# A change to a kernel

A Trainium2 kernel in Tile for eight cores. Each change is traced through the code before it is run; then its result is given, and at the end why.

## The inputs

From the reference program:

~~~python
D_MODEL = 1024
BATCH = 1
SEQ = 128
DEPTH = 2
DEC_BATCH = 1
DEC_SEQ = 512
PAST_LEN = 128
GRID_W = 64
FNET_GROUPS = 4
FNET_GDIM = 64
FNET_WIDTH = FNET_GROUPS * FNET_GDIM
RET_HEADS = 6
RET_DK = 64
RET_DV = 64
HG_HEADS = 6
HG_DK = 64
HG_DV = 64
RET_WIDTH = RET_HEADS * RET_DV
HG_WIDTH = HG_HEADS * HG_DV
MIX_WIDTH = FNET_WIDTH + RET_WIDTH + HG_WIDTH
IN_SIZES = (FNET_WIDTH,
            RET_HEADS * RET_DK, RET_HEADS * RET_DK, RET_WIDTH, RET_WIDTH,
            HG_HEADS * HG_DK, HG_HEADS * HG_DK, HG_HEADS * HG_DK, HG_WIDTH, HG_WIDTH)
IN_WIDTH = sum(IN_SIZES)
D_FF = -(-(8 * D_MODEL) // (3 * 256)) * 256
CHUNK = 64
ROPE_BASE = 10000.0
LN_EPS = 1e-5
N_MOD = 6
ALPHA = (2 * DEPTH) ** 0.25
BETA = (8 * DEPTH) ** -0.25
kernel_name = "hybrid_fnet_retnet_hgrn2_diffusion_step"
_drawn_inputs = setup_float32
def setup_float32(seed: int = 0) -> dict:
    key = jax.random.key(0)
    ks = jax.random.split(key, 17)
    f32 = jnp.float32
    def nrm(k, shape, s):
        return s * jax.random.normal(k, shape, f32)
    base_decay = np.log(-np.log(1.0 - 2.0 ** (-5.0 - np.arange(RET_HEADS))))
    return {
        "x_prompt": nrm(ks[0], (BATCH, SEQ, D_MODEL), 1.0),
        "x_sample": nrm(ks[1], (DEC_BATCH, DEC_SEQ, D_MODEL), 1.0),
        "c": nrm(ks[2], (DEC_BATCH, D_MODEL), 1.0),
        "state_ret": nrm(ks[3], (DEC_BATCH, DEPTH, 2, RET_HEADS, RET_DK, RET_DV), 0.5),
        "state_hgrn": nrm(ks[4], (DEC_BATCH, DEPTH, 2, HG_HEADS, HG_DK, HG_DV), 0.5),
        "c_ctx": nrm(ks[5], (D_MODEL,), 1.0),
        "w_mod": nrm(ks[6], (DEPTH, D_MODEL, N_MOD * D_MODEL), 0.5 * D_MODEL ** -0.5),
        "b_mod": nrm(ks[7], (DEPTH, N_MOD * D_MODEL), 0.02),
        "w_in": nrm(ks[8], (DEPTH, D_MODEL, IN_WIDTH), D_MODEL ** -0.5),
        "w_out": nrm(ks[9], (DEPTH, MIX_WIDTH, D_MODEL), BETA * MIX_WIDTH ** -0.5),
        "ret_log_decay": jnp.asarray(base_decay, f32) + nrm(ks[10], (DEPTH, 2, RET_HEADS), 0.05),
        "hg_lower_bound": nrm(ks[11], (2, DEPTH, HG_HEADS * HG_DK), 1.0),
        "ln_g": 1.0 + nrm(ks[12], (DEPTH, 2, D_MODEL), 0.02),
        "ln_b": nrm(ks[13], (DEPTH, 2, D_MODEL), 0.02),
        "w_gate": nrm(ks[14], (DEPTH, D_MODEL, D_FF), D_MODEL ** -0.5),
        "w_up": nrm(ks[15], (DEPTH, D_MODEL, D_FF), D_MODEL ** -0.5),
        "w_down": nrm(ks[16], (DEPTH, D_FF, D_MODEL), BETA * D_FF ** -0.5),
    }
def setup_float32(seed=0):
    import zlib
    import numpy as np
    out = dict(_drawn_inputs(seed))
    spreads = {}
    factors = {'state_ret': 7.103, 'state_hgrn': 169.257}
    for name, (base, spread) in spreads.items():
        noise = np.random.default_rng([zlib.crc32(name.encode()), seed]).standard_normal(out[name].shape)
        drawn = base * np.exp(spread * noise) if base else spread * noise
        out[name] = __import__('jax').numpy.asarray(drawn.astype(out[name].dtype))
    for name, factor in factors.items():
        out[name] = (out[name] * factor).astype(out[name].dtype)
    return out
def setup_inputs():
    return {k: jnp.asarray(v).astype(jnp.bfloat16) for k, v in setup_float32(0).items()}
~~~

## The kernel

This version passes the check below. Parts that the changes do not touch are left out, as marked.

~~~python
import numpy as np
import ml_dtypes
import concourse.bass as bass
from concourse import mybir
BF = mybir.dt.bfloat16
F32 = mybir.dt.float32
U8 = mybir.dt.uint8
AF = mybir.ActivationFunctionType
ALU = mybir.AluOpType
NBF = ml_dtypes.bfloat16
EIGHT = ("core_a", "core_b", "hbm")
ALPHA = float(4.0 ** 0.25)
EPS = 1e-5
CLAMP = -40.0
NL = 7
def input_shard_spec():
    return {
        "w_gate": (None, None, EIGHT),
        "w_up": (None, None, EIGHT),
    }
def _constants():
    c = {}
# ... lines 23 to 59 left out
    ang = np.concatenate([np.tile(inv[:, None] * (pos // 64)[None], (2, 1)), np.tile(inv[:, None] * (pos % 64)[None], (2, 1))], 0)
# ... lines 61 to 71 left out
        cp = (r % 4) * 16 + np.arange(16)
# ... lines 73 to 78 left out
def kernel(tc, ins, outs):
    nc = tc.nc
    G = [list(range(8))]
    V, S, P, PE = nc.vector, nc.scalar, nc.gpsimd, nc.tensor
    S.preload_act_table_set("natural_log_exp_and_others")
    pid = nc.sync.partition_id()
# ... lines 85 to 87 left out
    with ExitStack() as es:
        cp = es.enter_context(tc.sbuf_pool(name="const", bufs=1))
        wp = es.enter_context(tc.sbuf_pool(name="wts", bufs=1))
# ... lines 91 to 94 left out
        def raw(pool, tag, cols, name):
            return pool.tile([128, cols], BF, name=name, tag=tag)[:, :]
        def k3(a, k):
            return a.rearrange("p (k t) -> p k t", k=k)
        def dbl(name):
            return pp.tile([128, 1024], F32, name=name, tag="pp")
        def sgl(name, dt=F32):
            return sg.tile([128, 512 if dt == F32 else 1024], dt, name=name, tag="sg")
        def mm(out, lhsT, rhs, first, last):
            PE.matmul(out, lhsT, rhs, start=first, stop=last)
        sv = cp.tile([80, 128], BF, name="sv")
        nc.sync.dma_start(out=sv[0:8, :], in_=ins["c_ctx"][:].rearrange("(k p) -> k p", p=128))
        nc.sync.dma_start(out=sv[8:16, :], in_=ins["c"][0, :].rearrange("(k p) -> k p", p=128))
        nc.sync.dma_start(out=sv[16:48, :], in_=ins["ln_g"][:, :, :].rearrange("l a (k p) -> (l a k) p", p=128))
        nc.sync.dma_start(out=sv[48:80, :], in_=ins["ln_b"][:, :, :].rearrange("l a (k p) -> (l a k) p", p=128))
        svb = cp.tile([96, 128], BF, name="svb")
        def const(name, shape, dt, arr, eng=None):
            tl = cp.tile(shape, dt, name=name)
            npdt = NBF if dt == BF else np.uint8
            src = nc.inline_tensor(np.ascontiguousarray(arr.reshape(128, -1)).astype(npdt), name="ct_" + name)
            dst = tl[:] if len(shape) == 2 else tl[:].rearrange("p a b -> p (a b)") if len(shape) == 3 else tl[:].rearrange("p a b c -> p (a b c)")
            (eng or nc.sync).dma_start(out=dst, in_=src[:, :])
            return tl
        mats = const("mats", [128, 5, 128], BF, con["mats"])
        IDN, CMAT, B1, ONE, ROT = (mats[:, i, :] for i in range(5))
        xs = k3(raw(ap, "A", 5760, "xs")[:, 0:5120], 5)
        for b in range(4):
            nc.sync.dma_start(out=xs[:, b, :], in_=ins["x_sample"][0, 128 * b:128 * b + 128, :])
        nc.sync.dma_start(out=xs[:, 4, :], in_=ins["x_prompt"][0, :, :])
        wmod = [raw(wp, tg, n, f"wm_{tg}")[:, 0:6144].rearrange("p (c k n) -> p c k n", c=6, k=8) for tg, n in (("gu", 6144), ("wd", 24576))]
        def load_wm(l, chunks):
            for c in chunks:
                nc.sync.dma_start(out=wmod[l][:, c, :, :], in_=ins["w_mod"][l, :, bass.ds(pid * 128 + 1024 * c, 128)].rearrange("(k p) n -> p k n", p=128))
        load_wm(0, (0, 1))
        nc.sync.dma_start(out=svb[:], in_=ins["b_mod"][:, :].rearrange("l (k p) -> (l k) p", p=128))
        def load_win(l):
            wt = k3(raw(wp, "wt", 4096, f"wt{l}"), 8)
            wv = wp.tile([128, 8, 192], BF, name=f"wv{l}", tag="wv")
            wu = wp.tile([128, 8, 128], BF, name=f"wu{l}", tag="wu")
            W = ins["w_in"]
            off = {"rq": 256, "rk": 640, "rv": 1024, "rg": 1408, "hq": 1792, "hff": 2176, "hfb": 2560, "hi": 2944, "hg": 3328}
            def ld(dst, base):
                nc.sync.dma_start(out=dst, in_=W[l, :, bass.ds(hd * 64 + base, 64)].rearrange("(k p) n -> p k n", p=128))
            ld(wt[:, :, 256:320], off["hff"])
            ld(wt[:, :, 320:384], off["hfb"])
            ld(wt[:, :, 128:192], off["hq"])
            ld(wt[:, :, 0:64], off["rq"])
            ld(wt[:, :, 64:128], off["rk"])
            ld(wv[:, :, 0:64], off["rv"])
            ld(wv[:, :, 64:128], off["hi"])
            ld(wt[:, :, 384:448], off["rg"])
            ld(wt[:, :, 448:512], off["hg"])
            g0 = (pid // 4) * 64
            for h in range(2):
                nc.sync.dma_start(out=wu[:, :, 64 * h:64 * h + 64], in_=W[l, :, bass.ds(g0 + 128 * h, 64)].rearrange("(k p) n -> p k n", p=128))
            S.copy(wt[:, :, 192:256], wt[:, :, 128:192])
            return wt, wv, wu
        win = [load_win(0)]
        lgb = cp.tile([128, 4], BF, name="lgb")
        nc.sync.dma_start(out=lgb[:], in_=ins["ret_log_decay"][:, :, bass.ds(hd, 1)].rearrange("l a o -> o (l a)").to_broadcast([128, 4]))
        hl = cp.tile([128, 2], BF, name="hl")
        for d in range(2):
            for l in range(2):
                nc.sync.dma_start(out=hl[64 * d:64 * d + 64, l:l + 1], in_=ins["hg_lower_bound"][d, l, bass.ds(hd * 64, 64)].rearrange("(a o) -> a o", o=1))
        mfc = const("mf", [128, NL, 128], BF, con["mf"])
        mbc = const("mb", [128, NL, 128], BF, con["mb"])
# ... lines 161 to 164 left out
        wdft = cp.tile([128, 64], BF, name="wdft")
        wdd = nc.inline_tensor(con["wdft"].astype(NBF), name="ct_wdft")
        nc.sync.dma_start(out=wdft[:], in_=wdd[bass.ds(pid, 1), :, :].rearrange("o p n -> (o p) n"))
        s0 = []
        for l in range(2):
            tl = cp.tile([128, 2, 64], BF, name=f"s0_{l}")
            for d in range(2):
                nc.sync.dma_start(out=tl[64 * d:64 * d + 64, 0, :], in_=ins["state_ret"][0, l, d, bass.ds(hd, 1), :, :].rearrange("o d v -> (o d) v"))
                nc.sync.dma_start(out=tl[64 * d:64 * d + 64, 1, :], in_=ins["state_hgrn"][0, l, d, bass.ds(hd, 1), :, :].rearrange("o d v -> (o d) v"))
            s0.append(tl)
        xo = raw(ap, "hallp", 1024, "xo")[0:80, :]
        nc.sync.dma_start(out=xo[0:16, :], in_=ins["x_prompt"][0, bass.ds(pid * 16, 16), :])
        nc.sync.dma_start(out=xo[16:80, :], in_=ins["x_sample"][0, bass.ds(pid * 64, 64), :])
        d128 = const("d128", [128, 2, 128], BF, con["d128"])
        d512 = const("d512", [128, 4, 2, 512], BF, con["d512"])
        load_wm(0, (2, 3, 4, 5))
        load_wm(1, range(6))
        def load_wo(l):
            wo = k3(raw(wp, "wo", 8192, "wo"), 8)
            W = ins["w_out"]
            nc.sync.dma_start(out=wo[0:64, 0:6, :], in_=W[l, 256:640, :].rearrange("(r p) n -> p r n", p=64))
            nc.sync.dma_start(out=wo[64:128, 0:6, :], in_=W[l, 640:1024, :].rearrange("(r p) n -> p r n", p=64))
            nc.sync.dma_start(out=wo[:, 6:8, :], in_=W[l, 0:256, :].rearrange("(h p) n -> p h n", p=128))
            return wo
        def load_gu(l):
            gu = raw(wp, "gu", 6144, "gu")
            wg, wu = k3(gu[:, 0:2816], 8), k3(gu[:, 2816:5632], 8)
            nc.sync.dma_start(out=wg, in_=ins["w_gate"][l].rearrange("(k p) n -> p k n", p=128))
            nc.sync.dma_start(out=wu, in_=ins["w_up"][l].rearrange("(k p) n -> p k n", p=128))
            return wg, wu
        def load_wd(l):
            wd = raw(wp, "wd", 24576, "wd").rearrange("p (f r n) -> p f r n", f=3, r=8)
            src = ins["w_down"][l].rearrange("(r f) n -> f r n", f=352)
            for ft in range(3):
                n = 128 if ft < 2 else 96
                for rr in range(0, 8, 2):
                    nc.sync.dma_start(out=wd[0:n, ft, rr:rr + 2, :], in_=src[ft * 128:ft * 128 + n, rr:rr + 2, :])
            return wd
        epst = cp.tile([128, 1], F32, name="epst")
# ... lines 204 to 206 left out
        svT = cp.tile([128, 80], F32, name="svT")
        V.tensor_copy(svT[:], pst[:, 0:80])
        bT = cp.tile([128, 2, 48], F32, name="bT")
        def silu_parts(dst, gc, e, shape_l):
            S.activation(e, gc, AF.Exp, scale=-1.0)
            S.activation(e, e, AF.Ln, bias=1.0)
            S.activation(dst, e, AF.Exp, scale=-1.0)
        cc16 = cp.tile([128, 16], F32, name="cc16")
        ce = cp.tile([128, 16], F32, name="ce")
        csg = cp.tile([128, 16], F32, name="csg")
        cT = cp.tile([128, 2, 8], BF, name="cT")
        V.tensor_scalar(cc16[:], svT[:, 0:16], CLAMP, None, op0=ALU.max)
        silu_parts(csg[:], cc16[:], ce[:], None)
        V.tensor_tensor(cT[:].rearrange("p a k -> p (a k)"), svT[:, 0:16], csg[:], op=ALU.mult)
        mods = []
        def bias_table():
            pst = sgl("svbT", BF)
            PE.transpose(pst[:, 0:96], svb[:, :], IDN[0:96, 0:96])
            V.tensor_copy(bT[:].rearrange("p l c -> p (l c)"), pst[:, 0:96])
            for o in (8, 32):
                V.tensor_scalar(bT[:, :, o:o + 8], bT[:, :, o:o + 8], 1.0, None, op0=ALU.add)
        def modulation(l, chunks):
            n_ = len(chunks)
            ps = sgl("modps")
            for i, c in enumerate(chunks):
                for k in range(8):
                    mm(ps[:, 2 * i:2 * i + 2], wmod[l][:, c, k, :], cT[:, :, k], k == 0, k == 7)
            mine = cp.tile([128, 2 * n_], F32, name=f"modm{l}_{n_}")
            S.copy(mine[:], ps[:, 0:2 * n_])
            allm = cp.tile([128, 8, 2 * n_], F32, name=f"moda{l}_{n_}")
            with tc.collective(replica_groups=G, shared_outs=[allm[:]], sems=1) as cc:
                n = cc.remote_dma_broadcast_einops(allm[:], mine[:], remote_sem=cc.sems[0], repeat="R p f -> S p R f")
                cc.wait_inc(cc.sems[0], n, acquire=[allm[:]])
            for i, c in enumerate(chunks):
                V.tensor_tensor(mods[l][:, 8 * c:8 * c + 8, :], allm[:, :, 2 * i:2 * i + 2], bT[:, l, 8 * c:8 * c + 8].rearrange("p (r o) -> p r o", o=1).to_broadcast([128, 8, 2]), op=ALU.add)
        def expand(name, src2, tag):
            tl = cp.tile([128, 8, 80], BF, name=name, tag=tag)
            for c, (a, b) in enumerate(((0, 16), (16, 80))):
                S.copy(tl[:, :, a:b], src2(c).to_broadcast([128, 8, b - a]))
            return tl
        def mod_table(l, chunk):
            return expand(f"mt{chunk}_{l}", lambda c: mods[l][:, 8 * chunk:8 * chunk + 8, c:c + 1], f"mt{chunk}")
        def ln_table(base, l, a):
            o = base + 16 * l + 8 * a
            return expand(f"lt{base}{a}_{l}", lambda c: svT[:, o:o + 8].rearrange("p (k o) -> p k o", o=1), f"lt{base}{a}")
        def tables_a(l):
            return dict(g1=mod_table(l, 2), ga=ln_table(16, l, 0), ba=ln_table(48, l, 0), sh2=mod_table(l, 3), sc2=mod_table(l, 4))
        def tables_b(l):
            return dict(g2=mod_table(l, 5), gc=ln_table(16, l, 1), bc=ln_table(48, l, 1))
        mods = [cp.tile([128, 48, 2], F32, name=f"mods{l}") for l in range(2)]
        st = ap.tile([128, 5, 2, 6], F32, name="bnst")
        mv = ap.tile([128, 5, 2], F32, name="bnmv")
        rs5 = ap.tile([128, 2, 5], F32, name="rs5")
        for b in range(5):
            for q in range(2):
                V.bn_stats(st[:, b, q, :], xs[:, b, 512 * q:512 * q + 512])
            V.bn_aggr(mv[:, b, :], st[:, b, :, :].rearrange("p a b -> p (a b)"))
            S.activation(rs5[:, 0, b:b + 1], mv[:, b, 1:2], AF.Ln, bias=epst[:])
            S.activation(rs5[:, 0, b:b + 1], rs5[:, 0, b:b + 1], AF.Exp, scale=-0.5)
            V.scalar_tensor_tensor(rs5[:, 1, b:b + 1], mv[:, b, 0:1], -1.0, rs5[:, 0, b:b + 1], op0=ALU.mult, op1=ALU.mult)
            S.activation(xs[:, b, :], xs[:, b, :], AF.Identity, scale=rs5[:, 0, b:b + 1], bias=rs5[:, 1, b:b + 1])
        bias_table()
        modulation(0, (0, 1))
        hT0 = k3(raw(ap, "D", 5120, "hT0"), 8)
        for k in range(8):
            ps = sgl("xT", BF)
            for b in range(5):
                PE.transpose(ps[:, 128 * b:128 * b + 128], xs[:, b, 128 * k:128 * k + 128], IDN)
            for c, (a, b) in ((1, (0, 512)), (0, (512, 640))):
                if k % 2:
                    S.activation(hT0[:, k, a:b], ps[:, a:b], AF.Identity, scale=mods[0][:, 8 + k, c:c + 1], bias=mods[0][:, k, c:c + 1])
                else:
                    V.tensor_scalar(hT0[:, k, a:b], ps[:, a:b], mods[0][:, 8 + k, c:c + 1], mods[0][:, k, c:c + 1], op0=ALU.mult, op1=ALU.add)
        pre = wp.tile([128, 8192], BF, name="pre", tag="wo")[:, :].bitcast(F32)
        it = pre[:, 0:896]
# ... lines 282 to 289 left out
        ip = ap.tile([128, 1], F32, name="ip")
        P.iota(ip[:], [[0, 1]], base=0, channel_multiplier=1, allow_small_or_imprecise_dtypes=True)
        lg = cp.tile([128, 4], F32, name="lg")
        S.activation(lg[:], lgb[:], AF.Exp)
        V.tensor_scalar(lg[:], lg[:], -1.0, None, op0=ALU.mult)
        lg5 = cp.tile([128, 4], F32, name="lg5")
        V.tensor_scalar(lg5[:], lg[:], 513.0, None, op0=ALU.mult)
        lgn = cp.tile([128, 4], F32, name="lgn")
        V.tensor_scalar(lgn[:], lg[:], -1.0, None, op0=ALU.mult)
        lg127 = cp.tile([128, 4], F32, name="lg127")
        V.tensor_scalar(lg127[:], lg[:], 127.0, None, op0=ALU.mult)
        T, XF, XB, ZT = [], [], [], []
        for l in range(2):
# ... lines 303 to 306 left out
            tt = cp.tile([128, 896], BF, name=f"T{l}")
# ... lines 308 to 310 left out
            xf = cp.tile([64, 512], BF, name=f"XF{l}")
            xb = cp.tile([64, 512], BF, name=f"XB{l}")
# ... lines 313 to 316 left out
            z = cp.tile([128, 2], F32, name=f"Z{l}")
# ... lines 318 to 320 left out
        hm = cp.tile([128, 1], F32, name="hm")
        he = cp.tile([128, 2], F32, name="he")
        lb = cp.tile([128, 1], F32, name="lb")
        oml = cp.tile([128, 1], F32, name="oml")
# ... lines 325 to 332 left out
        for l in range(NL + 2):
            z = cp.tile([128, 512], BF, name=f"qz{l}")
            P.memset(z[:], 0.0)
            qz.append(z)
        zer = cp.tile([128, 320], BF, name="zer")
        P.memset(zer[:], 0.0)
        ysb = cp.tile([128, 5, 2, 48], BF, name="ysb")
        P.memset(ysb[:], 0.0)
        stsrc = cp.tile([128, 2, 2, 64], BF, name="stsrc")
        def wv_dft(l):
            wt, wv, wu = win[l]
            wuT = k3(raw(ap, "hallp", 1024, "wuT"), 8)
            ps = sgl("wuTp", BF)
            for k in range(8):
                PE.transpose(ps[:, 128 * k:128 * k + 128], wu[:, k, :], IDN)
            S.copy(wuT[:].rearrange("p k t -> p (k t)"), ps[:, :])
            ps = sgl("wyp")
            for k in range(8):
                mm(ps[:, 64 * k:64 * k + 64], wuT[:, k, :], wdft[:, :], True, True)
            S.copy(wv[:, :, 128:192], ps[:, :].rearrange("p (k t) -> p k t", k=8))
        def owner_x():
            ps = sgl("xoT", BF)
            for k in range(8):
                PE.transpose(ps[:, 80 * k:80 * k + 80], xo[:, 128 * k:128 * k + 128], IDN[0:80, 0:80])
            xT = ap.tile([128, 8, 80], BF, name="xT", tag="xr0")
            V.tensor_copy(xT[:], ps[:, 0:640].rearrange("p (k t) -> p k t", k=8))
            return xT
        xcnt = [0]
        def lnorm(y):
# ... lines 362 to 371 left out
            rstd = rp.tile([128, 80], F32, name="rstd", tag="rstd")
# ... lines 373 to 377 left out
        def residual(ps, gtab, xcur, gt, bt):
# ... lines 379 to 383 left out
            V.tensor_tensor(tv, psv, gtab[:].rearrange("p (h m) t -> p h (m t)", h=2), op=ALU.mult)
            V.scalar_tensor_tensor(y[:], xcur[:], ALPHA, t[:], op0=ALU.mult, op1=ALU.add)
            yn = lnorm(y)
            xcnt[0] += 1
            xn = ap.tile([128, 8, 80], BF, name="xn", tag=f"xr{xcnt[0] % 2}")
            V.tensor_tensor(yn[:], yn[:], gt[:], op=ALU.mult)
            V.tensor_tensor(xn[:], yn[:], bt[:], op=ALU.add)
            return xn
        def modulate_ag(x, sct, sht, name):
            yn = lnorm(x)
            h = k3(raw(rp, "E", 640, "hmod"), 8)
            V.tensor_tensor(yn[:], yn[:], sct[:], op=ALU.mult)
            V.tensor_tensor(h[:], yn[:], sht[:], op=ALU.add)
            has = k3(raw(ap, "D", 5120, name + "s")[:, 0:4096], 8)
            hap = k3(raw(ap, "hallp", 1024, name + "p"), 8)
            with tc.collective(replica_groups=G, shared_outs=[has[:], hap[:]], sems=2) as cc:
                n0 = cc.remote_dma_broadcast_einops(has[:], h[:, :, 16:80], remote_sem=cc.sems[0], repeat="R p k t -> S p k (R t)")
                n1 = cc.remote_dma_broadcast_einops(hap[:], h[:, :, 0:16], remote_sem=cc.sems[1], repeat="R p k t -> S p k (R t)")
                cc.wait_inc(cc.sems[0], n0, acquire=[has[:]])
                cc.wait_inc(cc.sems[1], n1, acquire=[hap[:]])
            return (lambda k: has[:, k, :]), (lambda k: hap[:, k, :]), (lambda k, b: has[:, k, 128 * b:128 * b + 128] if b < 4 else hap[:, k, :])
        hsel = (lambda k: hT0[:, k, 0:512]), (lambda k: hT0[:, k, 512:640]), (lambda k, b: hT0[:, k, 128 * b:128 * b + 128])
        def owner_view(tl):
            return tl[:, :, 16:80], tl[:, :, 0:16]
        ta, tb, xT = None, None, None
        for l in range(2):
            wt, wv, wu = win[l]
            hs, hp, hb = hsel
            def load_ffn():
                gu = raw(wp, "gu", 6144, "gu")
                wd = raw(wp, "wd", 24576, "wd").rearrange("p (f r n) -> p f r n", f=3, r=8)
                wg, wup = k3(gu[:, 0:2816], 8), k3(gu[:, 2816:5632], 8)
                if l == 1:
                    S.copy(gu[0:1, 0:5632].rearrange("p (a b) -> p a b", a=2)[:, :, 0:1], hs(0)[0:1, 0:2].rearrange("p (a b) -> p a b", b=1))
                    S.copy(wd[0:1, :, :, :].rearrange("p f (r q) n -> p (f r) (q n)", q=2)[:, :, 0:1], hs(0)[0:1, 0:12].rearrange("p (a b) -> p a b", b=1))
                nc.sync.dma_start(out=wg, in_=ins["w_gate"][l].rearrange("(k p) n -> p k n", p=128))
                nc.sync.dma_start(out=wup, in_=ins["w_up"][l].rearrange("(k p) n -> p k n", p=128))
                src = ins["w_down"][l].rearrange("(r f) n -> f r n", f=352)
                for ft in range(3):
                    n = 128 if ft < 2 else 96
                    for rr in range(0, 8, 2):
                        nc.sync.dma_start(out=wd[0:n, ft, rr:rr + 2, :], in_=src[ft * 128:ft * 128 + n, rr:rr + 2, :])
                return wg, wup, wd
# ... lines 427 to 429 left out
            def f32t(name, tag=None):
                return raw(ap, tag or name, 1280, name).bitcast(F32)
            def bft(name, tag=None):
                return raw(ap, tag or name, 640, name)
            def proj(tile_i):
                ps = dbl(f"pj{tile_i}")
                for k in range(8):
                    mm(ps[:, 0:512], wt[:, k, 128 * tile_i:128 * tile_i + 128], hs(k), k == 0, k == 7)
                for k in range(8):
                    mm(ps[:, 512:640], wt[:, k, 128 * tile_i:128 * tile_i + 128], hp(k), k == 0, k == 7)
                return ps
# ... lines 441 to 472 left out
            EXS, INP, INS, EXP, ALLM = (tri[:, i, :] for i in range(5))
            vsb = k3(bft("vsb"), 5)
            box = {}
            def values():
                for b0, nb in ((0, 2), (2, 2), (4, 1)):
                    ps = sgl("vp")
                    for b in range(nb):
                        for k in range(8):
                            mm(ps[:, 192 * b:192 * b + 192], hb(k, b0 + b), wv[:, k, :], k == 0, k == 7)
                    pv = ps[:, 0:192 * nb].rearrange("p (b n) -> p b n", b=nb)
                    S.copy(vsb[:, b0:b0 + nb, :], pv[:, :, 0:128])
                    for cs in range(2):
                        S.copy(ysb[:, b0:b0 + nb, cs, :].rearrange("p b (h x) -> p b h x", h=3)[:, :, 0:3:2, :], pv[:, :, 128 + 32 * cs:160 + 32 * cs].rearrange("p b (h x) -> p b h x", h=2))
            def rope_qk():
                ps = proj(0)
                qk, t1, t2 = bft("qk", "ta"), bft("t1", "tb"), bft("t2", "tc")
                S.copy(qk, ps[:, 0:640])
                ps = dbl("rot")
                mm(ps[:, 0:512], ROT, qk[:, 0:512], True, True)
                mm(ps[:, 512:640], ROT, qk[:, 512:640], True, True)
                P.tensor_tensor(t1, qk, rope[:, 0, :], op=ALU.mult)
                V.tensor_tensor(t2, ps[:, 0:640], rope[:, 1, :], op=ALU.mult)
                box["qr"] = qr = bft("qr")[0:64, :]
                box["kr"] = kr = bft("kr")[0:64, :]
                V.tensor_tensor(qr, t1[0:64, :], t2[0:64, :], op=ALU.add)
                V.tensor_tensor(kr, t1[64:128, :], t2[64:128, :], op=ALU.add)
                box["qs0"] = qs0 = bft("qs0")[:, 0:512]
                V.tensor_tensor(qs0[0:64, :], qr[:, 0:512], XF[l][:], op=ALU.mult)
                V.tensor_tensor(qs0[64:128, :], qr[:, 0:512], XB[l][:], op=ALU.mult)
            def gates():
                ps = proj(3)
                box["gg"] = gg = bft("gg")
                sgg = bft("sgg", "sgg")
                V.tensor_scalar(gg, ps[:, 0:640], CLAMP, None, op0=ALU.max)
                silu_parts(sgg, gg, raw(rp, "F", 1280, "e2").bitcast(F32), None)
                P.tensor_tensor(gg, gg, sgg, op=ALU.mult)
            def ret_scores(jbs):
                qr, kr = box["qr"], box["kr"]
                for jb in jbs:
                    ps = sgl("rs")
                    if jb < 4:
                        mm(ps[:, :], kr[:, 128 * jb:128 * jb + 128], qr[:, 0:512], True, True)
                        V.tensor_tensor(arf[:, 512 * jb:512 * jb + 512], ps[:, :], T[l][:, 384 - 128 * jb:896 - 128 * jb], op=ALU.mult)
                    else:
                        mm(ps[:, 0:128], kr[:, 512:640], qr[:, 512:640], True, True)
                        V.tensor_tensor(arf[:, 2048:2176], ps[:, 0:128], T[l][:, 384:512], op=ALU.mult)
            def ret_out():
                box["o"] = o = dbl("o")
                mm(o[0:64, 0:512], s0[l][:, 0, :], box["qs0"], True, False)
                for jb in range(4):
                    mm(o[0:64, 0:512], vsb[:, jb, 0:64], arf[:, 512 * jb:512 * jb + 512], False, jb == 3)
                mm(o[0:64, 512:640], vsb[:, 4, 0:64], arf[:, 2048:2176], True, True)
            def fnet():
                psF = dbl("F")
                for jb in range(4):
                    for cs in range(2):
                        mm(psF[0:48, 0:512], ysb[:, jb, cs, :], d512[:, jb, cs, :], jb == 0 and cs == 0, jb == 3 and cs == 1)
                for cs in range(2):
                    mm(psF[0:48, 512:640], ysb[:, 4, cs, :], d128[:, cs, :], cs == 0, cs == 1)
                box["fsrc"] = fsrc = raw(ap, "L1", 1280, "fsrc")[0:16, :].rearrange("p (h s t) -> p h s t", h=2, s=8)
                for h in range(2):
                    S.copy(fsrc[:, h, :, 16:80], psF[32 * h:32 * h + 16, 0:512].rearrange("p (s t) -> p s t", s=8))
                    S.copy(fsrc[:, h, :, 0:16], psF[32 * h:32 * h + 16, 512:640].rearrange("p (s t) -> p s t", s=8))
            def level_q(Q, E, s):
                w3 = lambda a: a.rearrange("p (b h s) -> p b h s", h=2, s=s)
                V.tensor_tensor(w3(Q[0:64, :])[:, :, 1, :], w3(qq[0:64, 0:512])[:, :, 1, :], w3(E[0:64, :])[:, :, 1, :], op=ALU.mult)
                V.tensor_tensor(w3(Q[64:128, :])[:, :, 0, :], w3(qq[64:128, 0:512])[:, :, 0, :], w3(E[64:128, :])[:, :, 0, :], op=ALU.mult)
            def level(lev):
                psD = sgl("D")
                for b in range(4):
                    mm(psD[0:64, 128 * b:128 * b + 128], nlT[:, b, 0:64], mfc[:, lev, :], True, True)
                    mm(psD[64:128, 128 * b:128 * b + 128], nlT[:, b, 64:128], mbc[:, lev, :], True, True)
                E = rp.tile([128, 512], BF, name="E", tag="E")
                K = rp.tile([128, 512], BF, name="K", tag="K")
                S.activation(E[:], psD[:, :], AF.Exp)
                (P if lev % 2 else V).tensor_tensor(K[:], kk[:, 0:512], E[:], op=ALU.mult)
                level_q(qz[lev], E, 1 << lev)
                psS = sgl("S")
                for b in range(4):
                    mm(psS[:, 128 * b:128 * b + 128], K[:, 128 * b:128 * b + 128], qz[lev][:, 128 * b:128 * b + 128], True, True)
                sv4 = psS[:, :].rearrange("p (b t) -> p b t", b=4)
                if lev == NL - 1:
                    S.copy(ahd, sv4)
                else:
                    V.copy_predicated(ahd, mask[:, lev:lev + 1, :].to_broadcast([128, 4, 128]), sv4)
            def diag():
                psS = sgl("S")
                for b in range(4):
                    mm(psS[:, 128 * b:128 * b + 128], kk[:, 128 * b:128 * b + 128], qq[:, 128 * b:128 * b + 128], True, True)
                V.copy_predicated(ahd, mask[:, NL - 1:NL, :].to_broadcast([128, 4, 128]), psS[:, :].rearrange("p (b t) -> p b t", b=4))
            def level7():
                psD = sgl("D")
                for b in range(4):
                    mm(psD[0:64, 128 * b:128 * b + 128], nlT[:, b, 0:64], EXS if b in (0, 2) else INP, True, True)
                    mm(psD[64:128, 128 * b:128 * b + 128], nlT[:, b, 64:128], EXP if b in (1, 3) else INS, True, True)
                E = rp.tile([128, 512], BF, name="E", tag="E")
                K = rp.tile([128, 512], BF, name="K", tag="K")
                S.activation(E[:], psD[:, :], AF.Exp)
                P.tensor_tensor(K[:], kk[:, 0:512], E[:], op=ALU.mult)
                level_q(qz[7], E, 128)
                psS = sgl("S")
                for jb in range(4):
                    mm(psS[:, 128 * jb:128 * jb + 128], K[:, 128 * jb:128 * jb + 128], qz[7][:, 128 * (jb ^ 1):128 * (jb ^ 1) + 128], True, True)
                for h in range(2):
                    S.copy(ah[:, 1024 * h + 256 * h + 128:1024 * h + 256 * h + 128 + 768].rearrange("p (j x) -> p j x", x=384)[:, :, 0:128], psS[:, 256 * h:256 * h + 256].rearrange("p (j x) -> p j x", j=2))
            def level8():
                psD = sgl("D")
                for b in range(4):
                    co = slice(128 * b, 128 * b + 128)
                    fw = [(b, EXS if b < 2 else INP)] + ([(1, ALLM)] if b == 0 else [(2, ALLM)] if b == 3 else [])
                    bw = [(b, INS if b < 2 else EXP)] + ([(1, ALLM)] if b == 0 else [(2, ALLM)] if b == 3 else [])
                    for i, (bb, m) in enumerate(fw):
                        mm(psD[0:64, co], nlT[:, bb, 0:64], m, i == 0, i == len(fw) - 1)
                    for i, (bb, m) in enumerate(bw):
                        mm(psD[64:128, co], nlT[:, bb, 64:128], m, i == 0, i == len(bw) - 1)
                E = rp.tile([128, 512], BF, name="E", tag="E")
                K = rp.tile([128, 512], BF, name="K", tag="K")
                S.activation(E[:], psD[:, :], AF.Exp)
                P.tensor_tensor(K[:], kk[:, 0:512], E[:], op=ALU.mult)
                level_q(qz[8], E, 256)
                for j2 in range(2):
                    i0 = 256 if j2 == 0 else 0
                    psS = sgl("S")
                    for j in range(2):
                        jb = 2 * j2 + j
                        mm(psS[:, 256 * j:256 * j + 256], K[:, 128 * jb:128 * jb + 128], qz[8][:, i0:i0 + 256], True, True)
                    S.copy(ah[:, 1024 * j2:1024 * j2 + 1024].rearrange("p (j i) -> p j i", j=2)[:, :, i0:i0 + 256], psS[:, :].rearrange("p (j i) -> p j i", j=2))
            def initial():
                psD = sgl("D")
                for b in range(4):
                    co = slice(128 * b, 128 * b + 128)
                    fw = [(b, INP)] + [(x, ALLM) for x in range(b)]
                    bw = [(b, INS)] + [(x, ALLM) for x in range(b + 1, 4)]
                    for i, (bb, m) in enumerate(fw):
                        mm(psD[0:64, co], nlT[:, bb, 0:64], m, i == 0, i == len(fw) - 1)
                    for i, (bb, m) in enumerate(bw):
                        mm(psD[64:128, co], nlT[:, bb, 64:128], m, i == 0, i == len(bw) - 1)
                E = rp.tile([128, 512], BF, name="E", tag="E")
                S.activation(E[:], psD[:, :], AF.Exp)
                box["Q0"] = Q = rp.tile([128, 512], BF, name="Q", tag="K")
                V.tensor_tensor(Q[:], qq[:, 0:512], E[:], op=ALU.mult)
            def prompt_decay():
                psD = dbl("Dp")
                for lev in range(8):
                    co = slice(128 * lev, 128 * lev + 128)
                    mm(psD[0:64, co], nlT[:, 4, 0:64], mfc[:, lev, :] if lev < 7 else EXS, True, True)
                    mm(psD[64:128, co], nlT[:, 4, 64:128], mbc[:, lev, :] if lev < 7 else EXP, True, True)
                E = raw(ap, "u", 1280, "Ep")[:, 0:1024]
                S.activation(E, psD[:, :], AF.Exp)
                box["Kp"] = K = raw(ap, "hallp", 1024, "Kp")
                box["Qp"] = Q = aa[:, 4864:5760]
                V.tensor_tensor(k3(Q, 7), hmask[:], qq[:, 512:640].rearrange("p (o t) -> p o t", o=1).to_broadcast([128, 7, 128]), op=ALU.mult)
                P.tensor_tensor(k3(K, 8), k3(E, 8), kk[:, 512:640].rearrange("p (o t) -> p o t", o=1).to_broadcast([128, 8, 128]), op=ALU.mult)
                V.tensor_tensor(Q, Q, E[:, 0:896], op=ALU.mult)
            def prompt_scores():
                K, Q = box["Kp"], box["Qp"]
                psS = dbl("Sp")
                for lev in range(7):
                    mm(psS[:, 128 * lev:128 * lev + 128], K[:, 128 * lev:128 * lev + 128], Q[:, 128 * lev:128 * lev + 128], True, True)
                mm(psS[:, 896:1024], kk[:, 512:640], qq[:, 512:640], True, True)
                S.copy(ahp, psS[:, 768:896])
                for lev in list(range(6)) + [7]:
                    V.copy_predicated(ahp, mask[:, min(lev, 6), :], psS[:, 128 * lev:128 * lev + 128])
            def prompt_states():
                K, kr = box["Kp"], box["kr"]
                pst = sgl("kfT", BF)
                PE.transpose(pst[:, 0:128], K[:, 896:1024], IDN)
                PE.transpose(pst[:, 128:192], kr[:, 512:640], IDN[0:64, 0:64])
                kf = ap.tile([128, 2, 128], BF, name="kf")
                S.copy(kf[:, 1, :], pst[:, 0:128])
                for d in range(2):
                    V.tensor_scalar(kf[:, 0, 64 * d:64 * d + 64], pst[:, 128:192], ZT[l][:, d:d + 1], None, op0=ALU.mult)
                ps = sgl("fst")
                mm(ps[:, 0:64], kf[:, 0, :], vsb[:, 4, 0:64], True, True)
                mm(ps[:, 64:128], kf[:, 1, :], vsb[:, 4, 64:128], True, True)
                S.copy(stsrc[:, l, :, :].rearrange("p a v -> p (a v)"), ps[:, 0:128])
            if l == 0:
                xT = owner_x()
                wv_dft(0)
            level(6)
            values()
            level(0)
            rope_qk()
            level(1)
            gates()
            level(2)
            prompt_decay()
            level(3)
            if l == 0:
                modulation(0, (2, 3, 4, 5))
                modulation(1, range(6))
            fnet()
            level(4)
            prompt_scores()
            level(5)
            ret_scores((0, 1))
            diag()
            ret_scores((2, 3, 4))
            level7()
            ret_out()
            o, gg = box["o"], box["gg"]
            level8()
            initial()
            mm(o[64:128, 512:640], vsb[:, 4, 64:128], ahp, True, True)
            mm(o[64:128, 0:512], s0[l][:, 1, :], box["Q0"][:], True, False)
            for jb in range(4):
                mm(o[64:128, 0:512], vsb[:, jb, 64:128], ah[:, 512 * jb:512 * jb + 512], False, jb == 3)
            ob = bft("ob", "tb")
            S.copy(ob, o[:, 0:640])
            oc = dbl("oc")
            mm(oc[:, 0:512], CMAT, ob[:, 0:512], True, True)
# ... lines 684 to 695 left out
            ms, mp = owner_view(msrc)
            k8 = lambda a: a.rearrange("p (s t) -> p s t", s=8)
            V.tensor_tensor(ms, k8(rst[:, 0:512]), k8(og[:, 0:512]), op=ALU.mult)
            V.tensor_tensor(mp, k8(rst[:, 512:640]), k8(og[:, 512:640]), op=ALU.mult)
            fsrc = box["fsrc"]
            mall = k3(bft("mall", "qr"), 8)
            fall = ap.tile([128, 2, 80], BF, name="fall")
            with tc.collective(replica_groups=G, shared_outs=[mall[:], fall[:]], sems=2) as cc:
                n = cc.remote_dma_broadcast_einops(fall[:], fsrc, remote_sem=cc.sems[1], rearrange="R p h S f -> S (R p) h f")
                cc.wait_inc(cc.sems[1], n, acquire=[fall[:]])
                n = cc.remote_dma_broadcast_einops(mall[:], msrc, remote_sem=cc.sems[0], rearrange="R p S f -> S p R f")
                cc.wait_inc(cc.sems[0], n, acquire=[mall[:]])
            prompt_states()
            if l == 0:
                wg, wup, wd = load_ffn()
                ta, tb = tables_a(0), tables_b(0)
            ps = dbl("wo")
            for m in range(8):
                oo = 512 * (m // 4) + 80 * (m % 4)
                for k in [6, 7, 0, 1, 2, 3, 4, 5]:
                    rhs = mall[:, k, :] if k < 6 else fall[:, k - 6, :]
                    mm(ps[:, oo:oo + 80], wo[:, k, 128 * m:128 * m + 128], rhs, k == 6, k == 5)
            x1 = residual(ps, ta["g1"], xT, ta["ga"], ta["ba"])
            hs2, hp2, _ = modulate_ag(x1, ta["sc2"], ta["sh2"], "hall")
            if l == 0:
                ta = tables_a(1)
                sh1, sc1 = mod_table(1, 0), mod_table(1, 1)
                win.append(load_win(1))
            else:
                stall = k3(raw(wp, "wt", 4096, "stall")[:, 0:2048], 8)
                with tc.collective(replica_groups=G, shared_outs=[stall[:]], sems=1) as cc:
                    n = cc.remote_dma_broadcast_einops(stall[:], stsrc[:].rearrange("p l a v -> p (l a v)"), remote_sem=cc.sems[0], repeat="R p f -> S p R f")
                    cc.wait_inc(cc.sems[0], n, acquire=[stall[:]])
                for ll in range(2):
                    for a in range(2):
# ... lines 731 to 735 left out
            for ft in range(3):
# ... lines 737 to 752 left out
                with tc.collective(replica_groups=G, shared_outs=[hall3[ft][:]], sems=1) as cc:
                    n = cc.remote_dma_broadcast_einops(hall3[ft][:], hsrc[ft][:], remote_sem=cc.sems[0], rearrange="R p S f -> S p R f")
                    cc.wait_inc(cc.sems[0], n, acquire=[hall3[ft][:]])
            if l == 0:
                wv_dft(1)
# ... lines 758 to 776 left out
        with tc.collective(replica_groups=G, shared_outs=[xall[:]], sems=1) as cc:
            n = cc.remote_dma_broadcast_einops(xall[:], xf[:], remote_sem=cc.sems[0], repeat="R p f -> S p R f")
            cc.wait_inc(cc.sems[0], n, acquire=[xall[:]])
        nc.sync.dma_start(out=outs[0][0, :, :].rearrange("(r p) d -> p r d", p=16), in_=xall[0:16, :, :])
        nc.sync.dma_start(out=outs[1][0, :, :].rearrange("(r p) d -> p r d", p=64), in_=xall[16:80, :, :])
~~~

## The check

Each version is built for the chip and then run in the instruction-level simulator with its race detector on. The run must end, and the outputs must be finite and agree with the reference within bounds. A version can fail by a data race, a semaphore race, a deadlock, NaN or inf, wrong values, a read of memory that it has not written, or a refusal by the build. The simulator fills memory that was never written with NaN and refuses most reads of bytes that still belong to an earlier tile. Tile gives a tile its slot at its first write; tiles of one tag take their slots in the order in which the code first writes them, while other ready work may be reordered; a deadlock over slots is found when the kernel is built. The race detector takes semaphore waits and drains, with what follows from them, as order. Queue order serves between TensorE's matmuls and transposes, except in the row-tile case below; on another engine it does not order a compute instruction's write after an earlier compute instruction's read, whatever the distance. It also counts as data races, when nothing orders them, two engines on one PSUM bank and 32-partition quadrant, reads included; two matmuls from different row tiles of one tiling mode into one bank and quadrant; and two Pool instructions in which different Q7 cores both read or both write the same 16 partitions, the cores being counted from each operand's start partition. A wait on an engine's compute instruction covers its earlier compute instructions. Most reads of SBUF or PSUM bytes last written under another tensor's name are refused, padding included.

## Change 1, to the kernel above

~~~diff
--- before.py
+++ after.py
@@ -117,15 +117,17 @@
             return tl
         mats = const("mats", [128, 5, 128], BF, con["mats"])
         IDN, CMAT, B1, ONE, ROT = (mats[:, i, :] for i in range(5))
+        wmod = [k3(raw(wp, tg, n, f"wm_{tg}")[:, 0:6144], 8) for tg, n in (("gu", 6144), ("wd", 24576))]
+        def load_wm(l, lo, hi):
+            nt = (hi - lo) // 8
+            for h in range(0, nt, 2):
+                o = 16 * lo + 128 * h
+                nc.sync.dma_start(out=wmod[l][:, :, o:o + 256], in_=ins["w_mod"][l, :, bass.ds(pid * (128 * nt) + 128 * (lo + h), 256)].rearrange("(k p) n -> p k n", p=128))
+        load_wm(0, 0, 16)
         xs = k3(raw(ap, "A", 5760, "xs")[:, 0:5120], 5)
         for b in range(4):
             nc.sync.dma_start(out=xs[:, b, :], in_=ins["x_sample"][0, 128 * b:128 * b + 128, :])
         nc.sync.dma_start(out=xs[:, 4, :], in_=ins["x_prompt"][0, :, :])
-        wmod = [raw(wp, tg, n, f"wm_{tg}")[:, 0:6144].rearrange("p (c k n) -> p c k n", c=6, k=8) for tg, n in (("gu", 6144), ("wd", 24576))]
-        def load_wm(l, chunks):
-            for c in chunks:
-                nc.sync.dma_start(out=wmod[l][:, c, :, :], in_=ins["w_mod"][l, :, bass.ds(pid * 128 + 1024 * c, 128)].rearrange("(k p) n -> p k n", p=128))
-        load_wm(0, (0, 1))
         nc.sync.dma_start(out=svb[:], in_=ins["b_mod"][:, :].rearrange("l (k p) -> (l k) p", p=128))
         def load_win(l):
             wt = k3(raw(wp, "wt", 4096, f"wt{l}"), 8)
@@ -177,8 +179,8 @@
         nc.sync.dma_start(out=xo[16:80, :], in_=ins["x_sample"][0, bass.ds(pid * 64, 64), :])
         d128 = const("d128", [128, 2, 128], BF, con["d128"])
         d512 = const("d512", [128, 4, 2, 512], BF, con["d512"])
-        load_wm(0, (2, 3, 4, 5))
-        load_wm(1, range(6))
+        load_wm(0, 16, 48)
+        load_wm(1, 0, 48)
         def load_wo(l):
             wo = k3(raw(wp, "wo", 8192, "wo"), 8)
             W = ins["w_out"]
@@ -225,20 +227,19 @@
             V.tensor_copy(bT[:].rearrange("p l c -> p (l c)"), pst[:, 0:96])
             for o in (8, 32):
                 V.tensor_scalar(bT[:, :, o:o + 8], bT[:, :, o:o + 8], 1.0, None, op0=ALU.add)
-        def modulation(l, chunks):
-            n_ = len(chunks)
+        def modulation(l, lo, hi):
+            nt = (hi - lo) // 8
             ps = sgl("modps")
-            for i, c in enumerate(chunks):
+            for i in range(nt):
                 for k in range(8):
-                    mm(ps[:, 2 * i:2 * i + 2], wmod[l][:, c, k, :], cT[:, :, k], k == 0, k == 7)
-            mine = cp.tile([128, 2 * n_], F32, name=f"modm{l}_{n_}")
-            S.copy(mine[:], ps[:, 0:2 * n_])
-            allm = cp.tile([128, 8, 2 * n_], F32, name=f"moda{l}_{n_}")
+                    mm(ps[:, 2 * i:2 * i + 2], wmod[l][:, k, 128 * ((lo // 8) + i):128 * ((lo // 8) + i) + 128], cT[:, :, k], k == 0, k == 7)
+            mine = cp.tile([128, 2 * nt], F32, name=f"modm{l}_{nt}")
+            S.copy(mine[:], ps[:, 0:2 * nt])
+            allm = cp.tile([128, 8, 2 * nt], F32, name=f"moda{l}_{nt}")
             with tc.collective(replica_groups=G, shared_outs=[allm[:]], sems=1) as cc:
                 n = cc.remote_dma_broadcast_einops(allm[:], mine[:], remote_sem=cc.sems[0], repeat="R p f -> S p R f")
                 cc.wait_inc(cc.sems[0], n, acquire=[allm[:]])
-            for i, c in enumerate(chunks):
-                V.tensor_tensor(mods[l][:, 8 * c:8 * c + 8, :], allm[:, :, 2 * i:2 * i + 2], bT[:, l, 8 * c:8 * c + 8].rearrange("p (r o) -> p r o", o=1).to_broadcast([128, 8, 2]), op=ALU.add)
+            V.tensor_tensor(mods[l][:, lo:hi, :], allm[:].rearrange("p r (i c) -> p (r i) c", c=2), bT[:, l, lo:hi].rearrange("p (r o) -> p r o", o=1).to_broadcast([128, hi - lo, 2]), op=ALU.add)
         def expand(name, src2, tag):
             tl = cp.tile([128, 8, 80], BF, name=name, tag=tag)
             for c, (a, b) in enumerate(((0, 16), (16, 80))):
@@ -264,9 +265,12 @@
             S.activation(rs5[:, 0, b:b + 1], mv[:, b, 1:2], AF.Ln, bias=epst[:])
             S.activation(rs5[:, 0, b:b + 1], rs5[:, 0, b:b + 1], AF.Exp, scale=-0.5)
             V.scalar_tensor_tensor(rs5[:, 1, b:b + 1], mv[:, b, 0:1], -1.0, rs5[:, 0, b:b + 1], op0=ALU.mult, op1=ALU.mult)
-            S.activation(xs[:, b, :], xs[:, b, :], AF.Identity, scale=rs5[:, 0, b:b + 1], bias=rs5[:, 1, b:b + 1])
+            if b in (3, 4):
+                V.tensor_scalar(xs[:, b, :], xs[:, b, :], rs5[:, 0, b:b + 1], rs5[:, 1, b:b + 1], op0=ALU.mult, op1=ALU.add)
+            else:
+                S.activation(xs[:, b, :], xs[:, b, :], AF.Identity, scale=rs5[:, 0, b:b + 1], bias=rs5[:, 1, b:b + 1])
         bias_table()
-        modulation(0, (0, 1))
+        modulation(0, 0, 16)
         hT0 = k3(raw(ap, "D", 5120, "hT0"), 8)
         for k in range(8):
             ps = sgl("xT", BF)
@@ -394,14 +398,18 @@
             h = k3(raw(rp, "E", 640, "hmod"), 8)
             V.tensor_tensor(yn[:], yn[:], sct[:], op=ALU.mult)
             V.tensor_tensor(h[:], yn[:], sht[:], op=ALU.add)
-            has = k3(raw(ap, "D", 5120, name + "s")[:, 0:4096], 8)
+            hb_ = raw(ap, "D", 5120, name + "s")
+            hasl = [k3(hb_[:, 2048 * i:2048 * i + 2048], 4) for i in range(2)]
             hap = k3(raw(ap, "hallp", 1024, name + "p"), 8)
-            with tc.collective(replica_groups=G, shared_outs=[has[:], hap[:]], sems=2) as cc:
-                n0 = cc.remote_dma_broadcast_einops(has[:], h[:, :, 16:80], remote_sem=cc.sems[0], repeat="R p k t -> S p k (R t)")
-                n1 = cc.remote_dma_broadcast_einops(hap[:], h[:, :, 0:16], remote_sem=cc.sems[1], repeat="R p k t -> S p k (R t)")
-                cc.wait_inc(cc.sems[0], n0, acquire=[has[:]])
-                cc.wait_inc(cc.sems[1], n1, acquire=[hap[:]])
-            return (lambda k: has[:, k, :]), (lambda k: hap[:, k, :]), (lambda k, b: has[:, k, 128 * b:128 * b + 128] if b < 4 else hap[:, k, :])
+            with tc.collective(replica_groups=G, shared_outs=[hasl[0], hasl[1], hap[:]], sems=3) as cc:
+                n0 = cc.remote_dma_broadcast_einops(hasl[0], h[:, 0:4, 16:80], remote_sem=cc.sems[0], repeat="R p k t -> S p k (R t)")
+                n1 = cc.remote_dma_broadcast_einops(hasl[1], h[:, 4:8, 16:80], remote_sem=cc.sems[1], repeat="R p k t -> S p k (R t)")
+                n2 = cc.remote_dma_broadcast_einops(hap[:], h[:, :, 0:16], remote_sem=cc.sems[2], repeat="R p k t -> S p k (R t)")
+                cc.wait_inc(cc.sems[0], n0, acquire=[hasl[0]])
+                cc.wait_inc(cc.sems[1], n1, acquire=[hasl[1]])
+                cc.wait_inc(cc.sems[2], n2, acquire=[hap[:]])
+            has = lambda k: hasl[k // 4][:, k % 4, :]
+            return has, (lambda k: hap[:, k, :]), (lambda k, b: has(k)[:, 128 * b:128 * b + 128] if b < 4 else hap[:, k, :])
         hsel = (lambda k: hT0[:, k, 0:512]), (lambda k: hT0[:, k, 512:640]), (lambda k, b: hT0[:, k, 128 * b:128 * b + 128])
         def owner_view(tl):
             return tl[:, :, 16:80], tl[:, :, 0:16]
@@ -537,7 +545,7 @@
                 w3 = lambda a: a.rearrange("p (b h s) -> p b h s", h=2, s=s)
                 V.tensor_tensor(w3(Q[0:64, :])[:, :, 1, :], w3(qq[0:64, 0:512])[:, :, 1, :], w3(E[0:64, :])[:, :, 1, :], op=ALU.mult)
                 V.tensor_tensor(w3(Q[64:128, :])[:, :, 0, :], w3(qq[64:128, 0:512])[:, :, 0, :], w3(E[64:128, :])[:, :, 0, :], op=ALU.mult)
-            def level(lev):
+            def lev_a(lev):
                 psD = sgl("D")
                 for b in range(4):
                     mm(psD[0:64, 128 * b:128 * b + 128], nlT[:, b, 0:64], mfc[:, lev, :], True, True)
@@ -547,6 +555,9 @@
                 S.activation(E[:], psD[:, :], AF.Exp)
                 (P if lev % 2 else V).tensor_tensor(K[:], kk[:, 0:512], E[:], op=ALU.mult)
                 level_q(qz[lev], E, 1 << lev)
+                box[lev] = K
+            def lev_b(lev):
+                K = box[lev]
                 psS = sgl("S")
                 for b in range(4):
                     mm(psS[:, 128 * b:128 * b + 128], K[:, 128 * b:128 * b + 128], qz[lev][:, 128 * b:128 * b + 128], True, True)
@@ -560,7 +571,7 @@
                 for b in range(4):
                     mm(psS[:, 128 * b:128 * b + 128], kk[:, 128 * b:128 * b + 128], qq[:, 128 * b:128 * b + 128], True, True)
                 V.copy_predicated(ahd, mask[:, NL - 1:NL, :].to_broadcast([128, 4, 128]), psS[:, :].rearrange("p (b t) -> p b t", b=4))
-            def level7():
+            def lev_a7():
                 psD = sgl("D")
                 for b in range(4):
                     mm(psD[0:64, 128 * b:128 * b + 128], nlT[:, b, 0:64], EXS if b in (0, 2) else INP, True, True)
@@ -570,12 +581,15 @@
                 S.activation(E[:], psD[:, :], AF.Exp)
                 P.tensor_tensor(K[:], kk[:, 0:512], E[:], op=ALU.mult)
                 level_q(qz[7], E, 128)
+                box[7] = K
+            def lev_b7():
+                K = box[7]
                 psS = sgl("S")
                 for jb in range(4):
                     mm(psS[:, 128 * jb:128 * jb + 128], K[:, 128 * jb:128 * jb + 128], qz[7][:, 128 * (jb ^ 1):128 * (jb ^ 1) + 128], True, True)
                 for h in range(2):
                     S.copy(ah[:, 1024 * h + 256 * h + 128:1024 * h + 256 * h + 128 + 768].rearrange("p (j x) -> p j x", x=384)[:, :, 0:128], psS[:, 256 * h:256 * h + 256].rearrange("p (j x) -> p j x", j=2))
-            def level8():
+            def lev_a8():
                 psD = sgl("D")
                 for b in range(4):
                     co = slice(128 * b, 128 * b + 128)
@@ -590,6 +604,9 @@
                 S.activation(E[:], psD[:, :], AF.Exp)
                 P.tensor_tensor(K[:], kk[:, 0:512], E[:], op=ALU.mult)
                 level_q(qz[8], E, 256)
+                box[8] = K
+            def lev_b8():
+                K = box[8]
                 for j2 in range(2):
                     i0 = 256 if j2 == 0 else 0
                     psS = sgl("S")
@@ -646,33 +663,40 @@
                 mm(ps[:, 0:64], kf[:, 0, :], vsb[:, 4, 0:64], True, True)
                 mm(ps[:, 64:128], kf[:, 1, :], vsb[:, 4, 64:128], True, True)
                 S.copy(stsrc[:, l, :, :].rearrange("p a v -> p (a v)"), ps[:, 0:128])
+            lev_a(6)
             if l == 0:
-                xT = owner_x()
                 wv_dft(0)
-            level(6)
             values()
-            level(0)
+            lev_a(0)
+            lev_b(6)
             rope_qk()
-            level(1)
+            lev_a(1)
+            lev_b(0)
             gates()
-            level(2)
+            lev_a(2)
+            lev_b(1)
             prompt_decay()
-            level(3)
+            lev_a(3)
+            lev_b(2)
+            lev_a(4)
+            lev_b(3)
+            ret_scores((0, 1))
+            prompt_scores()
+            lev_a(5)
+            lev_b(4)
+            ret_scores((2, 3, 4))
+            lev_a7()
+            lev_b(5)
+            diag()
             if l == 0:
-                modulation(0, (2, 3, 4, 5))
-                modulation(1, range(6))
+                modulation(0, 16, 48)
+            lev_a8()
+            lev_b7()
+            ret_out()
+            initial()
+            lev_b8()
             fnet()
-            level(4)
-            prompt_scores()
-            level(5)
-            ret_scores((0, 1))
-            diag()
-            ret_scores((2, 3, 4))
-            level7()
-            ret_out()
             o, gg = box["o"], box["gg"]
-            level8()
-            initial()
             mm(o[64:128, 512:640], vsb[:, 4, 64:128], ahp, True, True)
             mm(o[64:128, 0:512], s0[l][:, 1, :], box["Q0"][:], True, False)
             for jb in range(4):
@@ -707,7 +731,9 @@
                 cc.wait_inc(cc.sems[0], n, acquire=[mall[:]])
             prompt_states()
             if l == 0:
+                modulation(1, 0, 48)
                 wg, wup, wd = load_ffn()
+                xT = owner_x()
                 ta, tb = tables_a(0), tables_b(0)
             ps = dbl("wo")
             for m in range(8):
~~~

### Trace

1. Hunks in order.
 - `wmod`/`load_wm`: the view changes from [128,6,8,128] to [128,8,768] on tags "gu" and "wd". Loads are 256 columns wide, and the first load now comes before the `xs` loads.
 - Later `load_wm` calls: ranges (16,48) and (0,48).
 - `modulation`: takes column-tile ranges, and one `V.tensor_tensor` replaces the per-chunk adds. Touches `modm*`, `moda*`, one "sg" PSUM tile.
 - LN of `xs`: blocks 3 and 4 move to `V.tensor_scalar`.
 - `modulate_ag`: the `has` broadcast is split into two k-halves of tag "D", with three semaphores.
 - `level`, `level7` and `level8` are split into a/b halves carrying `box[lev]`, tags "E", "K", "sg".
 - Call order: rewritten. `owner_x()` leaves the place before `wv_dft(0)`.
 - Tail: `modulation(1, 0, 48)` and `xT = owner_x()` now surround `load_ffn()`.

2. Do the new w_mod columns reach the right rows? For (0,16): nt=2, h=0 only, o=0, source starts at pid*256, width 256. Core r holds global tiles 2r and 2r+1. For (16,48): nt=4, h=0 and 2, o=256 and 512, source pid*512+128*(16+h). At pid=7, h=2 the end is 3584+2304+256=6144, exactly the width. For (0,48): nt=6, h=0,2,4, o=0,256,512, and the end for pid=7 is 5376+512+256=6144. So tile i on core r is global tile lo+r*nt+i.
 The matmul reads columns 128*(lo//8+i): 256 to 767 for (16,48), matching o. `allm[:].rearrange("p r (i c) -> p (r i) c", c=2)` puts element r*nt+i at `mods[l][:, lo + r*nt + i, :]`. Strides are 2nt for r and 2 for i, so they merge. The bias slice `bT[:, l, lo:hi]` has the same indices. The mapping agrees.

3. Are wmod reads still ahead of the FFN weights in the same slots? `modulation(0, 16, 48)` reads "gu" and `modulation(1, 0, 48)` reads "wd"; both come before `load_ffn()` writes `gu` and `wd`. `mods[1]` is first needed by `tables_a(1)`, and `mods[0]` chunks 2 to 5 by `tables_a(0)`, each later in the code. Names `modm0_2`, `modm0_4`, `modm1_6` stay distinct. Closed.

4. Is the new VectorE normalisation legal? `V.tensor_scalar(xs[:, b, :], ..., rs5[:, 0, b:b+1], rs5[:, 1, b:b+1], mult, add)` is in place with input and output the same bytes, element for element. Both pointer scalars are fp32, which the Trainium skill's VectorE page requires to match. Closed.

5. Split broadcast: `hb_[:, 0:2048]` viewed by `k3(...,4)` is [128,4,512], fed by `h[:, 0:4, 16:80]` repeated over eight cores (8*64=512). The second half holds k 4 to 7. `has(k)` uses `hasl[k // 4][:, k % 4, :]`: k=0 gives half 0 row 0, k=5 gives half 1 row 1, k=7 gives half 1 row 3. Each broadcast has its own semaphore and wait with acquire. `hs(0)[0:1, 0:12]` in `load_ffn` still slices a [128,512] AP. No fault.

6. Split levels. `lev_a(6)`, `lev_a(0)`, `lev_b(6)`: two K tiles are live. Middle: `lev_a(3)`, `lev_b(2)`, `lev_a(4)`, `lev_b(3)`: again two. End: `lev_a8`, `lev_b7`, then `initial()` takes a "K" tile for `Q0` before `lev_b8`: two. This needs two buffers of "K"; the `rp` pool's count is in left-out lines. If it were one, a slot cycle would follow. `lev_b(6)`, the plain `S.copy(ahd, sv4)`, still precedes the predicated copies 0 to 5 and `diag`, so values keep their order.

7. `fnet()` now takes its `dbl("F")` while `o` is live, then releases it at its copies. Two "pp" buffers suffice, and the following `oc` also coexisted with `o` before. `prompt_scores` follows `prompt_decay`; `box["Kp"]` is read last in `prompt_states`. `ret_scores((0, 1))` follows `rope_qk`. No dependency is broken.

8. `owner_x()` moves past several writers. What does it read? `xo = raw(ap, "hallp", 1024, "xo")[0:80, :]`, written by DMA in the preamble. Who else uses tag "hallp"? Among others, `wuT = k3(raw(ap, "hallp", 1024, "wuT"), 8)` in `wv_dft(0)`, `Kp` in `prompt_decay`, and `hap`. Previously `owner_x()` stood before `wv_dft(0)`, so all accesses of `xo` came before the next tile of the tag. Now the text order is: xo's DMA writes, `wuT` written and read, `Kp` written and read, and then the transposes reading `xo`.

9. How many slots has "hallp"? The line opening `ap` is left out. Printed uses bear on it: `tag=f"xr{xcnt[0] % 2}"` alternates two tags by hand in `ap`, "xs" and later score storage appear to share a 5760-column area, and "ta", "tb", "tc" are reused by name. Hand alternation is only useful with one buffer per tag, so one slot is the strong reading.

10. With one slot, `S.copy(wuT[:]..., ps[:, :])` needs the slot that `xo` holds. `xo` is released only after all its accessors, including the eight `PE.transpose(..., xo[...], IDN[0:80, 0:80])`. Could the scheduler run those early, as ready work? They write `ps = sgl("xoT", BF)`, a tile of tag "sg". Tiles of one tag are first written in code order, so "xoT" comes after `sgl("wyp")` of `wv_dft(0)` and all the later "sg" tiles. "wyp" is first written by `mm(ps[...], wuT[:, k, :], wdft[:, :], True, True)`, which reads `wuT`.
 The cycle is: `wuT` waits for the release of `xo`; that waits for the transposes into "xoT"; that tile waits its turn behind "wyp"; "wyp" waits for `wuT`. Nothing can move ahead.

11. Would two slots rescue it? Then `wuT` takes the second slot, is released after the "wyp" matmuls, and `Kp` takes it; `xo` stays until `owner_x`. That would be clean, and `xT` under "xr0" is first read by `residual`, after `owner_x`. The outcome therefore turns on the unseen buffer count, for which step 9 gives the evidence.

12. Weighing. The column remapping, the split broadcast, the VectorE normalisation and the level order all hold on paper. The remaining fault is the slot cycle on "hallp", which under one buffer holds on every schedule and is found while building, before any value is computed. A second slot dependency on "K" is possible but not indicated. The forecast is a deadlock over slots at build, caused by `xT = owner_x()` standing after `wv_dft(0)` and `prompt_decay()`.

Verdict before the run: it deadlocks (chance of passing: 8 in 100).

### Result

The version deadlocked.

~~~text
concourse.bass_interp.DeadlockException: Deadlock detected!
Tile lt160_1_1257 (needed by I-1258, InstTensorCopy from kernel.py::246) is waiting for a slot of tag 'lt160' of pool 'const' (bufs=1); all of that tag's slots are held by lt160_0_1094.
Tile lt480_1_1260 (needed by I-1261, InstTensorCopy from kernel.py::246) is waiting for a slot of tag 'lt480' of pool 'const' (bufs=1); all of that tag's slots are held by lt480_0_1097.
Tile lt161_1_1734 (needed by I-1735, InstTensorCopy from kernel.py::246) is waiting for a slot of tag 'lt161' of pool 'const' (bufs=1); all of that tag's slots are held by lt161_0_1109.
Tile lt481_1_1737 (needed by I-1738, InstTensorCopy from kernel.py::246) is waiting for a slot of tag 'lt481' of pool 'const' (bufs=1); all of that tag's slots are held by lt481_0_1112.
Tile wuT_502 (needed by I-512, InstTensorCopy from kernel.py::352) is waiting for a slot of tag 'hallp' of pool 'act' (bufs=1); all of that tag's slots are held by xo_179.
Tile hs2_1295 (needed by I-1296, InstMemset from kernel.py::761) is waiting for a slot of tag 'gg' of pool 'act' (bufs=1); all of that tag's slots are held by gg_667.
Tile gu_1064 (needed by I-1066, InstDMACopy from kernel.py::427) is waiting for a slot of tag 'gu' (without tag= or offset=, a tile's tag is its name) of pool 'wts' (bufs=1); all of that tag's slots are held by wm_gu_123.
Tile wd_1065 (needed by I-1068, InstDMACopy from kernel.py::433) is waiting for a slot of tag 'wd' (without tag= or offset=, a tile's tag is its name) of pool 'wts' (bufs=1); all of that tag's slots are held by wm_wd_124.
Tile wv1_1276 (needed by I-1283, InstDMACopy from kernel.py::139) is waiting for a slot of tag 'wv' of pool 'wts' (bufs=1); all of that tag's slots are held by wv0_134.
Tile wo_1740 (needed by I-1741, InstDMACopy from kernel.py::187) is waiting for a slot of tag 'wo' (without tag= or offset=, a tile's tag is its name) of pool 'wts' (bufs=1); all of that tag's slots are held by wo_419.
[cut]
~~~

## Trying a fix

Step 10 found this fault. The message's `wuT_502`, needed by I-512, waits for the one 'hallp' slot in pool 'act' (bufs=1), held by `xo_179`. The moved `xT = owner_x()` set it off; `xo` must be read before `wv_dft(0)`. The message is cut after `wo_1740`.

~~~diff
--- before.py
+++ after.py
@@ -666,4 +666,5 @@
             lev_a(6)
             if l == 0:
+                xT = owner_x()
                 wv_dft(0)
             values()
@@ -734,5 +735,4 @@
                 modulation(1, 0, 48)
                 wg, wup, wd = load_ffn()
-                xT = owner_x()
                 ta, tb = tables_a(0), tables_b(0)
             ps = dbl("wo")
~~~

With `owner_x()` ahead of `wv_dft(0)`, the tile "xoT" takes its turn before "wuTp" and "wyp", so `xo` is released without needing `wuT`. No tile is added; `xT` under "xr0" only lives longer, as in the kernel before the change. The risk is a fault hidden so far: the split broadcast, the two live "K" tiles, or the late `fnet()` with its "L1" tile. Those hold on the printed lines, so a pass is likely. Chance of passing: 85 in 100.

The patched version passed the check.

The run confirms that the moved call was the fault and that no second one lay behind it for this check. The patched version was not run on a chip. The patch cures the fault. It gives up only the late place of `owner_x()`, and `lev_a(6)` still comes ahead of it. The other hunks passed together; none was tested alone. That the late `fnet()` holds rests also on left-out lines, which open the pool of "pp" and may use "L1"; for this check the pass settles it.

## Why change 1 failed

A slot is freed only after all its tile's accessors, for `xo` the transposes in `owner_x()` included, and tiles of one tag are first written in code order; the second rule is in the check's description. Before the change, `owner_x()` stood directly before `wv_dft(0)`, so its output tile took its turn in "sg" ahead of "wuTp" and "wyp", and `xo` was released without needing `wuT`.

On a chip. The build stops while the instructions are being ordered, so no program exists and nothing reaches a chip.

The trace in hindsight. The forecast was right, and by the real cause. Step 8 found the moved reader of `xo`, and step 10 closed the ring through "sg"; the message confirms its first link, and the passing run agrees with the rest.

Step 9 guessed one buffer from naming habits, the opening of `ap` being left out; the message prints bufs=1, which makes step 11's two-slot escape moot.

Step 7's "the following `oc` also coexisted with `o` before" is not borne out: the last printed read of `o` is `S.copy(ob, o[:, 0:640])`, and the first matmul into `oc` reads `ob`, so no printed line needs both live. Lines after it are left out.

Step 6's doubt over buffers of "K" is settled for this check: the patched version keeps the same split and order of the levels, and it passed. The step's claim that one buffer would give a slot cycle does not follow from the printed lines. `lev_b(6)` writes an "S" tile that queues in "sg" behind nothing that needs the next "K" tile, so that tile's first write would only wait for it, and the later levels and `Q0` are alike.

Step 3 gives chunk 5 of `mods[0]` to `tables_a(0)`; it is `tables_b(0)`, called on the same line, that reads it, so the step's conclusion stands. The column arithmetic of step 2 recounts correctly.

To carry over. When a call that holds a tile's last read is moved later, list every tile of the same tag first written in between. If one of them needs the slot that the tile holds, as the first must with one buffer, check whether the moved reader must wait, through its own output tile's turn in code order or otherwise, for something that needs the blocked tile.
